# A change to a kernel

A Trainium2 kernel in Tile. Each change is traced through the code before it is run; then its result is given, and at the end why.

## The inputs

From the reference program:

~~~python
D_MODEL = 1024
BATCH = 1
SEQ = 256
DEPTH = 2
N_MIXERS = 2
N_SSM_LAYERS = (DEPTH + 1) // 2
N_ATTN_LAYERS = DEPTH // 2
SSM_WIDTH = D_MODEL
SSM_GROUP = 16
SSM_GROUPS = SSM_WIDTH // SSM_GROUP
SSM_STATE = 64
DT_MIN = 1e-3
DT_MAX = 1e-1
HEAD_DIM = 128
N_HEADS = D_MODEL // HEAD_DIM
ATTN_WIDTH = N_HEADS * HEAD_DIM
ROT_DIM = HEAD_DIM // 4
ROPE_THETA = 500000.0
MOBA_BLOCK = 256
MOBA_TOPK = 3
Q_CHUNK = 128
NORM_EPS = 1e-6
MLA_HEADS = 8
MLA_NOPE = 64
MLA_ROPE = 32
MLA_V = 64
MLA_Q_RANK = 256
MLA_KV_RANK = 128
Q_BLOCK = 128
CONV_CH = 512
CONV_WIDTH = 31
RET_HEADS = 4
RET_DK = 128
RET_DV = 256
RET_CHUNK = 128
FFN_HIDDEN = -(-8 * D_MODEL // (3 * 256)) * 256
N_BRANCH = 3
ROPE_BASE = 10000.0
EPS = 1e-6
IN_SPLITS = (MLA_Q_RANK, MLA_KV_RANK, MLA_ROPE, 2 * CONV_CH,
             RET_HEADS * RET_DK, RET_HEADS * RET_DK, RET_HEADS * RET_DV, RET_HEADS * RET_DV,
             N_BRANCH * D_MODEL)
_drawn_inputs = setup_inputs
def setup_inputs(seed=0):
    out = dict(first_inputs(seed))
    for name, value in second_inputs(seed + 1).items():
        if name != "x":
            out[name + "_2"] = value
    return out
def setup_inputs(seed=0):
    import zlib
    import numpy as np
    out = dict(_drawn_inputs(seed))
    spreads = {}
    factors = {'norm_g': 3.538,
     'ssm_a_re': 43.493,
     'ssm_b_glu': 8.0,
     'attn_q_gain': 8.0,
     'attn_k_gain': 8.0,
     'ln_ffn_post_2': 16.783,
     'mla_q_norm_2': 21.819,
     'mla_kv_norm_2': 8.0,
     'conv_ln_g_2': 22.512,
     'conv_ln_b_2': 23.856,
     'ret_gn_g_2': 27.552,
     'ln_mix_post_2': 8.0,
     'ln_ffn_pre_2': 3.658,
     'conv_b_dw_2': 8.0,
     'ret_decay_logits_2': 29.72}
    for name, (base, spread) in spreads.items():
        noise = np.random.default_rng([zlib.crc32(name.encode()), seed]).standard_normal(out[name].shape)
        drawn = base * np.exp(spread * noise) if base else spread * noise
        out[name] = __import__('jax').numpy.asarray(drawn.astype(out[name].dtype))
    for name, factor in factors.items():
        out[name] = (out[name] * factor).astype(out[name].dtype)
    return out
~~~

## The kernel

This version passes the check below. Parts that the changes do not touch are left out, as marked.

~~~python
from contextlib import ExitStack
from collections import deque
import itertools
import math
import numpy as np
import concourse.bass as bass
import concourse.tile as tile
from concourse import mybir
F32 = mybir.dt.float32
F32R = mybir.dt.float32r
I32 = mybir.dt.int32
AF = mybir.ActivationFunctionType
ALU = mybir.AluOpType
AX = mybir.AxisListType
PSUM = bass.MemoryType.PSUM
DRAM = bass.MemoryType.DRAM
EPS = 1e-6
TAPS = 3
AHEAD = 4
EARLY = 3
ORDER = "k1 z1 q0 k0 v0 z0 q1 v1".split()
RATES = [1, 1, 1, 1, 1, 1, 2, 2]
C = 512
KT = 2
TWO_PI_HI, TWO_PI_MID, TWO_PI_LO = 6.28125, 0.0019350051879882812, 3.019916050561733e-07
MAGIC = 12582912.0
def col_layout():
    off, n = {}, 0
    for name, w in (("norm_g", 16), ("mix_pre", 16), ("ffn_pre", 16), ("mcg", 6),
                    ("dw", 248), ("dwb", 8), ("cln_g", 8), ("cln_b", 8), ("b_glu", 8), ("d", 8)):
        off[name] = n
        n += w
    return off, n
def row_layout():
    off, n = {}, 0
    for name, w in (("q_gain", 128), ("k_gain", 128), ("decay", 16), ("inv_m", 16), ("inv_r", 64)):
        off[name] = n
        n += w
    return off, n
COL, NCOL = col_layout()
ROW, NROW = row_layout()
class Net:
    def __init__(self, ctx, tc, I):
        self.tc, self.nc, self.I = tc, tc.nc, I
        nc = self.nc
        pool = lambda name, bufs, **k: ctx.enter_context(tc.tile_pool(name=name, bufs=bufs, **k))
# ... lines 47 to 55 left out
        self.load_after = self.split_after = self.wi = None
        self.n = 0
    def stage(self, pages, temps, raws=0, halves=0):
        if getattr(self, "ctx0", None):
            self.ctx0.close()
        self.ctx0 = ExitStack()
        self.temps = temps
        self.wn, self.more = {}, {"raw": raws, "hi": halves, "lo": halves}
        self.bp = self.ctx0.enter_context(self.tc.tile_pool(name=self.nm("bp"), bufs=pages))
        self.sp = self.ctx0.enter_context(self.tc.tile_pool(name=self.nm("sp"), bufs=2))
    def xpage(self):
        return [self.xp.tile([128, 1024], F32, tag="x", name=self.nm("x")) for _ in range(2)]
    def nm(self, s):
        self.n += 1
        return f"{s}_{self.n}"
    def page(self, shape, name, dt=F32):
        assert int(np.prod(shape[1:])) <= 1024, shape
        return self.bp.tile(shape, dt, tag="q4", name=self.nm(name))
    def tmp(self, shape, tag, bufs=None, dt=F32):
        n = int(np.prod(shape[1:]))
        assert n <= 512, shape
        if n > 32:
            tag, bufs = "pg", self.temps
        elif n <= 8:
            tag, bufs = "t8", 32
        else:
            tag, bufs = "t32", 16
        return self.sp.tile(shape, dt, tag=tag, name=self.nm(tag), **({"bufs": bufs} if bufs else {}))
    def small(self):
        return self.sm.tile([128, C], F32, tag="sm", name=self.nm("sm"))
    def acc(self):
        return self.mm.tile([128, C], F32, tag="mm", name=self.nm("mm"))
    def pump(self):
        self.drain(self.soon)
        for _ in range(self.rate):
            if self.fill:
                self.fill.popleft()()
        for _ in range(self.rate2):
            if self.fill2:
                (self.fill2.popleft() or (lambda: None))()
    def drain(self, q):
        while q:
            q.popleft()()
# ... lines 99 to 112 left out
    def wbuf(self, tag):
        i = self.wn[tag] = self.wn.get(tag, -1) + 1
        more = self.more.get(tag, 0)
        pool, bufs = (self.wp, 4) if i % (4 + more) < 4 else (self.sp, more)
        return pool.tile([128, KT, C], F32 if tag == "raw" else F32R, tag=tag, name=self.nm(tag), bufs=bufs)
    def wtile(self, src, kn, nn, pre=True):
        if pre and self.pre:
            return self.pre.popleft()
        nc = self.nc
        raw, hi, lo = (self.wbuf(t) for t in ("raw", "hi", "lo"))
        r, h, l = raw[:, :kn, :nn], hi[:, :kn, :nn], lo[:, :kn, :nn]
        with self.tc.issue_after(self.load_after.ins) if self.load_after else ExitStack():
            nc.sync.dma_start(r, src.rearrange("(k p) n -> p k n", p=128))
        after = self.split_after
        if self.wi is not None:
            if self.wi >= EARLY:
                after = None, self.pn_split[1]
            self.wi += 1
            if self.wi == 12:
                self.wi = None
        with self.tc.issue_after(after[0].ins) if after and after[0] else ExitStack():
            nc.scalar.activation(h, r, AF.Copy)
        with self.tc.issue_after(after[1].ins) if after else ExitStack():
            self.last_lo = nc.vector.tensor_tensor(l, r, h.bitcast(F32), op=ALU.subtract)
        return hi, lo
    def mm3(self, out, xh, xl, wh, wl, first, last):
        nc = self.nc
        nc.tensor.matmul(out, xh, wh, start=first, stop=False)
        nc.tensor.matmul(out, xh, wl, start=False, stop=False)
        nc.tensor.matmul(out, xl, wh, start=False, stop=last)
    def gemm(self, xs, W, c0, ncols, evac, pts=None):
        KB = len(xs)
        pts = [self.acc(), self.acc()]
        for k0 in range(0, KB, KT):
# ... lines 147 to 157 left out
    def split(self, dh, dl, src, scale=None):
        nc = self.nc
        if scale is None:
            nc.scalar.activation(dh, src, AF.Copy)
            nc.vector.tensor_tensor(dl, src, dh.bitcast(F32), op=ALU.subtract)
        else:
            a = nc.scalar.activation(dh, src, AF.Copy if isinstance(scale, float) else AF.Identity, scale=scale)
            self.last_split = a, nc.vector.scalar_tensor_tensor(dl, src, scale, dh.bitcast(F32), op0=ALU.mult, op1=ALU.subtract)
    def transposed(self, t, row, pages, nb, gains=None, scale=None):
# ... lines 167 to 181 left out
    def pages(self, nb, name="xT"):
        return [(self.page([128, min(4, nb - b), 256], name + "h", F32R), self.page([128, min(4, nb - b), 256], name + "l", F32R))
                for b in range(0, nb, 4)]
    def blocks(self, pages):
        return [(h[:, b, :], l[:, b, :]) for h, l in pages for b in range(h.shape[1])]
# ... lines 187 to 205 left out
    def out_rows(self, xs, W, x, post, out=None):
        nc = self.nc
        KB = len(xs)
# ... lines 209 to 211 left out
        pts = [[self.acc(), self.acc()] for _ in range(2)]
        late = deque()
        def product(t, n, k0, kn, hi, lo):
            s = slice(t * 128, t * 128 + 128)
            for k in range(kn):
                xh, xl = xs[k0 + k]
                self.mm3(pts[t][n], xh[:, s], xl[:, s], hi[:, k, :], lo[:, k, :], k0 + k == 0, k0 + k == KB - 1)
        tiles = [(k0, n) for k0 in range(0, KB, KT) for n in range(2)]
        for i, (k0, n) in enumerate(tiles):
# ... lines 221 to 253 left out
    def rsqrt1(self, v):
        nc = self.nc
        ts, stt = nc.vector.tensor_scalar, nc.vector.scalar_tensor_tensor
        y, w, u, z, w2, r = (self.tmp([128, 1], "r1") for _ in range(6))
        ts(y.bitcast(I32), v.bitcast(I32), -0.5, 1597463007.0, op0=ALU.mult, op1=ALU.add)
        stt(w, y, v, y, op0=ALU.mult, op1=ALU.mult)
        stt(u, w, -10.0 / 3, w, op0=ALU.add, op1=ALU.mult)
        stt(z, u, 5.0, y, op0=ALU.add, op1=ALU.mult)
        stt(w2, z, v, z, op0=ALU.mult, op1=ALU.mult)
        stt(r, w2, -64.0 / 3, z, op0=ALU.add, op1=ALU.mult)
        return r
    def brow(self, src, n, tag):
        t = self.page([128, n], tag)
        self.nc.scalar.dma_start(t, src.to_broadcast([128, n]) if src.shape[0] == 1 else src)
        return t
    def consts(self):
        nc, I = self.nc, self.I
        first = self.cp.tile([128, 232], F32, name="first")
        nc.scalar.dma_start(first, I["c_first"])
        self.ident, self.g0, self.prm = first[:, :128], first[:, 128:136], first[:, 136:]
        self.col = self.cp.tile([128, NCOL], F32, name="colp")
        nc.scalar.dma_start(self.col, I["c_cols"])
    def consts2(self):
        nc, I = self.nc, self.I
        self.row = self.sp.tile([128, NROW], F32, tag="rowp", name="rowp", bufs=1)
        nc.scalar.dma_start(self.row, I["c_rows"].to_broadcast([128, NROW]))
        self.mask = self.sp.tile([128, 128], F32, tag="mask", name="mask", bufs=1)
        nc.scalar.dma_start(self.mask, I["c_mask"])
        self.rope1 = self.sp.tile([128, 2, 2, 16], F32, tag="rope1", name="rope1", bufs=1)
        nc.scalar.dma_start(self.rope1, I["c_rope1"])
    def colp(self, name, i, w):
        o = COL[name] + i * w
        return self.col[:, o:o + w]
    def rowp(self, name, w):
        o = ROW[name]
        return self.row[:, o:o + w]
    def sincos(self, out_c, out_s, ang, tag, after=None):
        nc = self.nc
        sh = list(ang.shape)
# ... lines 293 to 307 left out
    def tables2(self):
        nc, I = self.nc, self.I
        late = lambda: self.tc.issue_after(self.last_lo.ins)
        pos_i = self.sp.tile([128, 2], I32, tag="pos_i", name="pos_i", bufs=1)
        nc.scalar.dma_start(pos_i, I["positions_2"].rearrange("b (t p) -> p (b t)", p=128))
        pos = self.sp.tile([128, 2], F32, tag="pos", name="pos", bufs=1)
# ... lines 314 to 316 left out
        self.cs = self.sp.tile([128, 2, 2, 80], F32, tag="cs", name="cs", bufs=1)
# ... lines 318 to 338 left out
        self.lg = self.sp.tile([128, 16], F32, tag="lg", name="lg", bufs=1)
# ... lines 340 to 344 left out
        self.dist = self.sp.tile([128, 2, 2, 256], F32, tag="dist", name="dist", bufs=1)
# ... lines 346 to 350 left out
    def raw_tiles(self, W, c0, ncols, KB):
        return [W[k0 * 128:(k0 + KT) * 128, c0 + n0:c0 + n0 + C] for k0 in range(0, KB, KT) for n0 in range(0, ncols, C)]
    def load_raw(self):
        tag = ("raw", "hi", "lo")[self.raw_n % 3]
        self.raw_n += 1
        raw = self.wbuf(tag).bitcast(F32)
        self.nc.sync.dma_start(raw, self.todo.popleft().rearrange("(k p) n -> p k n", p=128))
        self.pre.append(raw)
    def gemm_raw(self, xs, ncols, evac, after=None):
        nc = self.nc
        pts = [self.acc() for _ in range(ncols // 256)]
        tiles = [(k0, n0) for k0 in range(0, len(xs), KT) for n0 in range(0, ncols, C)]
        def tile(k0, n0):
            def go(after=after):
                raw = self.pre.popleft()
                for b in range(4):
                    o = pts[n0 // 256 + b // 2][:, (b % 2) * 256:(b % 2) * 256 + 256]
                    for k in range(KT):
                        with self.tc.issue_after(after.ins) if after else ExitStack():
                            self.last_raw = nc.tensor.matmul(o, raw[:, k, b * 128:b * 128 + 128], xs[k0 + k], start=k0 + k == 0 and b % 2 == 0,
                                                             stop=k0 + k == len(xs) - 1, skip_group_check=True)
                if self.todo:
                    self.load_raw()
                self.pump()
                if (k0, n0) == tiles[-1]:
                    for b in range(ncols // 128):
                        evac(b, pts[b // 2][:, (b % 2) * 256:(b % 2) * 256 + 256])
            return go
        return [tile(*t) for t in tiles]
    def gemm_t(self, xs, W, c0, ncols, evac, order=None):
        KB = len(xs)
        nc = self.nc
        order = order or range(0, KB, KT)
        pts = [self.acc() for _ in range(ncols // 256)]
        for k0 in order:
            for n0 in range(0, ncols, C):
                hi, lo = self.wtile(W[k0 * 128:(k0 + KT) * 128, c0 + n0:c0 + n0 + C], KT, C)
                for b in range(4):
                    o = pts[n0 // 256 + b // 2][:, (b % 2) * 256:(b % 2) * 256 + 256]
                    for k in range(KT):
                        xh, xl = xs[k0 + k]
                        wh, wl = hi[:, k, b * 128:b * 128 + 128], lo[:, k, b * 128:b * 128 + 128]
                        first, last = k0 == order[0] and k == 0, k0 == order[-1] and k == KT - 1
                        nc.tensor.matmul(o, wh, xh, start=first and b % 2 == 0, stop=False, skip_group_check=True)
                        nc.tensor.matmul(o, wh, xl, start=False, stop=False, skip_group_check=True)
                        nc.tensor.matmul(o, wl, xh, start=False, stop=last, skip_group_check=True)
                self.pump()
        for b in range(ncols // 128):
            evac(b, pts[b // 2][:, (b % 2) * 256:(b % 2) * 256 + 256])
    def s5_params(self):
        nc = self.nc
# ... lines 402 to 404 left out
        mk = lambda n, k=1: self.sp.tile([128, k, 32], F32, tag="s5" + n, name="s5" + n, bufs=1)
# ... lines 406 to 426 left out
        pw = self.sp.tile([128, 3, 32, 5], F32, tag="s5pw", name="s5pw", bufs=1)
# ... lines 428 to 430 left out
        def neg(k, n):
            ts(pw[:, 0, :, k:k + n], pw[:, 2, :, k:k + n], -1.0, None, op0=ALU.mult)
        def times(out, a, n, re, im):
            sh = [128, 2, 32, n]
            m = [self.sp.tile(sh, F32, tag="s5m%d" % n, name=self.nm("s5m"), bufs=2) for _ in range(2)]
            tt(m[0], a[:, 1:3], re[:, None].to_broadcast(sh), op=ALU.mult)
            tt(m[1], a[:, 0:2], im[:, None].to_broadcast(sh), op=ALU.mult)
            tt(out, m[0], m[1], op=ALU.add)
        neg(1, 1)
        bc = lambda a, n: a.to_broadcast([128, 32, n])
        ts(nr, pw[:, 1, :, 1], -1.0, None, op0=ALU.add)
        for k, n in ((1, 1), (2, 2)):
            times(pw[:, 1:3, :, k + 1:k + 1 + n], pw[:, :, :, 1:1 + n], n, bc(pw[:, 1, :, k:k + 1], n), bc(pw[:, 2, :, k:k + 1], n))
            neg(k + 1, n)
        ni = pw[:, 2, :, 1]
# ... lines 446 to 452 left out
        pf = self.sp.tile([128, 2, 32, 4], F32, tag="s5pf", name="s5pf", bufs=1)
        times(pf, pw[:, :, :, 0:4], 4, bc(t1[:, 0, :, None], 4), bc(t1[:, 1, :, None], 4))
        ps = [self.sp.tile([128, 32, 4], F32, tag="s5ps", name="s5ps", bufs=2) for _ in range(2)]
        tt(ps[0], pf[:, 0], pf[:, 1], op=ALU.add)
        tt(ps[1], pw[:, 1, :, 1:5], pw[:, 2, :, 1:5], op=ALU.add)
        self.Pf, self.Pc = (pf[:, 0], pf[:, 1], ps[0]), (pw[:, 1, :, 1:5], pw[:, 2, :, 1:5], ps[1])
        self.a8 = self.sp.tile([128, 2, 64], F32, tag="s5a8", name="s5a8", bufs=1)
        self.Q = self.sp.tile([128, 3, 16, 32], F32, tag="s5Q", name="s5Q", bufs=1)
        for o in range(2):
            nc.scalar.activation(self.a8[:, o].rearrange("p (r a) -> p r a", r=2), pw[:, 1 - o:3 - o, :, 4], AF.Copy)
        nc.scalar.activation(self.Q[:, :, 0, :], pw[:, :, :, 4], AF.Copy)
        yield
    def s5_x(self, src, name):
        x = self.page([128, 2, 32, 16], name)
        self.nc.vector.tensor_tensor(x[:, 0], src[:, 1], src[:, 0], op=ALU.subtract)
        self.nc.vector.scalar_tensor_tensor(x[:, 1], src[:, 0], -1.0, src[:, 1], op0=ALU.mult, op1=ALU.subtract)
        return x
    def s5_pows(self):
        v, Q = self.nc.vector, self.Q
        for n in (1, 2, 4, 8):
            sh = [128, 2, n, 32]
            m = [self.sp.tile([128, 512], F32, tag="s5pr", name=self.nm("s5q"), bufs=2)[:, :64 * n].rearrange("p (o k a) -> p o k a", o=2, k=n)
                 for _ in range(2)]
            for i in range(2):
                for o in range(2):
                    v.tensor_tensor(m[i][:, o], Q[:, 1 - i + o, 0:n], Q[:, 1 + i, n - 1:n, :].to_broadcast([128, n, 32]), op=ALU.mult)
            v.tensor_tensor(Q[:, 1:3, n:2 * n], m[0], m[1], op=ALU.add)
            v.tensor_scalar(Q[:, 0, n:2 * n], Q[:, 2, n:2 * n], -1.0, None, op0=ALU.mult)
    def cprod(self, q, P, Z, Zx):
        s = slice(8 * q, 8 * q + 8)
        sh = [128, 8, 4, 16]
        pw = lambda a: a[:, s, :, None].to_broadcast(sh)
        zz = lambda a: a[:, s, None, :].to_broadcast(sh)
        k = [self.sp.tile(sh, F32, tag="cmv", name=self.nm("cm"), bufs=3) for _ in range(3)]
        tt = self.nc.vector.tensor_tensor
        tt(k[0], pw(P[2]), zz(Z[:, 0]), op=ALU.mult)
        tt(k[2], pw(P[1]), zz(Zx[:, 1]), op=ALU.mult)
        tt(k[1], pw(P[0]), zz(Zx[:, 0]), op=ALU.mult)
        return k
    def s5_w(self, q):
        k = self.cprod(q, self.Pf, self.bc[0], self.Bx)
        w = [self.ws[:, q, i] for i in range(2)]
        for i in range(2):
            self.nc.vector.tensor_tensor(w[i].rearrange("p a b -> p (a b)"), k[0].rearrange("p a b c -> p (a b c)"),
                                         k[2 - i].rearrange("p a b c -> p (a b c)"), op=ALU.add)
        return w
    def s5_wt(self, W, q, w, after):
        nc = self.nc
        for i in range(2):
            pt = self.small()
            with self.tc.issue_after(after.ins):
                for j in range(4):
                    nc.tensor.transpose(pt[:, j * 128:(j + 1) * 128], w[i][:, j], self.ident)
            nc.scalar.activation(W[i][q // 2][:, 4 * (q % 2):4 * (q % 2) + 4], pt.rearrange("p (j n) -> p j n", j=4), AF.Copy)
    def s5_c(self, cab, q):
        k = self.cprod(q, self.Pc, self.bc[1], self.Cx)
        s = slice(8 * (q % 2), 8 * (q % 2) + 8)
        for i in range(2):
            self.nc.scalar.activation(cab[i][q // 2][:, s, 0], self.bc[1][:, i, 8 * q:8 * q + 8], AF.Copy)
            self.last_c = self.nc.vector.tensor_tensor(cab[i][q // 2][:, s, 1:5], k[0], k[2 - i], op=ALU.add)
    def s5(self, x_in):
        nc, I = self.nc, self.I
        tt = nc.vector.tensor_tensor
        s5p = self.ctx0.enter_context(self.tc.tile_pool(name="s5p", bufs=1))
        dp = self.ctx0.enter_context(self.tc.tile_pool(name="s5d", bufs=1, space=DRAM))
        ud = dp.tile([1024, 256], F32, name="s5ud")
        kd = dp.tile([1024, 112], F32, name="s5kd")
        yd = dp.tile([1024, 256], F32, name="s5yd")
        x = self.xpage()
        for t in range(2):
            nc.sync.dma_start(x[t], x_in[t * 128:(t + 1) * 128, :])
        warm = self.sp.tile([128, 1], F32, tag="warm", name="warm", bufs=1)
        nc.gpsimd.memset(warm, 0.0)
# ... lines 526 to 528 left out
        self.todo = deque(self.raw_tiles(Win, 0, C, 8) + self.raw_tiles(Win, C, C, 8) + self.raw_tiles(Win, 2 * C, C, 8) + self.raw_tiles(Win, 3 * C, C, 8))
        self.bc = [self.page([128, 2, 32, 16], "s5bc") for _ in range(2)]
        for i in range(12):
            self.load_raw()
            if i in (0, 2):
                nc.sync.dma_start(self.bc[i // 2].rearrange("p r q c -> p (r q c)"), I["c_s5"][:, i // 2 * 1024:(i // 2 + 1) * 1024])
        hT = [self.page([128, 4, 256], "s5x") for _ in range(2)]
        xr = [self.page([128, 1024], "s5xr") for _ in range(2)]
# ... lines 537 to 546 left out
        for b in range(0, 8, 2):
            pt = self.small()
            for i in range(2):
                for t in range(2):
                    nc.tensor.transpose(pt[:, i * 256 + t * 128:i * 256 + t * 128 + 128], xr[t][:, (b + i) * 128:(b + i + 1) * 128], self.ident)
            for i in range(2):
                last = nc.scalar.activation(hT[(b + i) // 4][:, (b + i) % 4], pt[:, i * 256:(i + 1) * 256], AF.Identity, scale=g0[:, b + i:b + i + 1])
            if b == 0:
                with self.tc.issue_after(last.ins):
                    sincos()
        next(params)
        xs = [h[:, b] for h in hT for b in range(4)]
        zs = [self.xp.tile([128, 4, 256], F32, tag="x", name=self.nm("s5z")) for _ in range(2)]
        def ev_u(b, p):
            d = self.tmp([128, 4, 64], "s5u")
            nc.scalar.activation(d, p.rearrange("p (j t) -> p t j", t=4), AF.Copy)
            nc.sync.dma_start(ud[b * 128:(b + 1) * 128, :], d.rearrange("p t j -> p (t j)"))
        def ev_z(b, p):
            nc.scalar.activation(zs[b // 4][:, b % 4], p, AF.Copy)
        Bd = [self.page([128, 32, 32], "s5Bd") for _ in range(2)]
        zp = self.sp.tile([128, 48], F32, tag="s5zt", name="s5zt", bufs=1)
# ... lines 568 to 571 left out
        U = s5p.tile([128, 16, 2, 64], F32, name="s5U")
        uv = ud.rearrange("(q n c) (t j) -> q t c n j", q=2, c=16, t=4)
        nc.scalar.dma_start(kv[:, :, 0:48], zp[:, None, :].to_broadcast([128, 8, 48]))
        self.Bx = self.s5_x(self.bc[0], "s5Bx")
        self.ws = s5p.tile([128, 4 * 17 * 64], F32, tag="s5X", name="s5w")[:, :4096].rearrange("p (q i a b) -> p q i a b", q=4, i=2, a=4)
        ws = [self.s5_w(q) for q in range(4)]
        self.Cx = self.s5_x(self.bc[1], "s5Cx")
        cab = [[self.sp.tile([128, 16, 5, 16], F32, tag="s5cab", name=self.nm("s5cab"), bufs=4) for _ in range(2)] for _ in range(2)]
        for q in range(4):
            self.s5_c(cab, q)
        m16 = self.sp.tile([128, 16], F32, tag="s5m16", name="s5m16", bufs=1)
        dk = self.sp.tile([128, 8, 16], F32, tag="s5dk", name="s5dk", bufs=1)
        with self.tc.issue_after(self.last_c.ins):
            nc.vector.tensor_reduce(m16, self.ident.rearrange("p (b c) -> p c b", c=16), axis=AX.X, op=ALU.add)
            tt(dk, m16[:, None, :].to_broadcast([128, 8, 16]), self.colp("d", 0, 8)[:, :, None].to_broadcast([128, 8, 16]), op=ALU.mult)
            self.s5_pows()
        for q in range(4):
            for i in range(2):
                wv = ws[q][i].rearrange("p a (b n) -> p (a b) n", b=2)
                for g in range(2):
                    s = slice(g * 64, g * 64 + 64)
                    nc.scalar.activation(Bd[i][s, 8 * q:8 * q + 8, g * 16:g * 16 + 16], wv[s, :, 0:16], AF.Copy, scale=1.0 if i == 0 else -1.0)
        self.rate = 1
        for h in range(2):
            for go in self.gemm_raw(xs, 512, lambda b, p, h=h: ev_u(4 * h + b, p)):
                go()
            for t in range(4):
                r = h * 64 + (3 - t) * 16
                self.load_after = (nc.sync, nc.scalar)[t % 2].dma_start(U[r:r + 16].rearrange("p a g j -> p (a g) j"), uv[h, t])
        Wl = [[self.page([128, 8, 128], "s5W") for _ in range(2)] for _ in range(2)]
        for q in range(4):
            self.s5_wt(Wl, q, ws[q], self.last_raw)
        def taps():
            pt = self.small()
            for pg in range(8):
                for i in range(2):
                    for q4 in range(4):
                        pr = 2 * (4 * (pg % 4) + q4) + pg // 4
                        nc.tensor.matmul(pt[q4 * 32:q4 * 32 + 32, pg * 64:pg * 64 + 64], Bd[i][:, pr, :],
                                         cab[i][pr // 16][:, pr % 16, 0:4].rearrange("p l c -> p (l c)"),
                                         start=i == 0, stop=i == 1, skip_group_check=True, tile_position=(0, q4 * 32))
            K = self.tmp([128, 8, 64], "s5K")
            nc.scalar.activation(K, pt.rearrange("p (a n) -> p a n", a=8), AF.Copy)
            tt(K[:, :, 0:16], K[:, :, 0:16], dk, op=ALU.add)
            nc.scalar.dma_start(kv[:, :, 48:112], K)
            M = [self.page([128, 8, 2, 64], "s5M") for _ in range(2)]
            km = kd.rearrange("(q m c) n -> q c m n", q=2, c=16)
            for q in range(2):
                for t in range(4):
                    r = q * 64 + (3 - t) * 16
                    for h in range(2):
                        (nc.sync, nc.scalar)[h].dma_start(M[h][r:r + 16].rearrange("p a g n -> p (a g) n"), km[q][:, 16 * h:16 * h + 16, 48 - 16 * t:112 - 16 * t])
            return M
        X = s5p.tile([128, 4 * 17 * 64], F32, tag="s5X", name="s5X").rearrange("p (g s r a) -> p g s r a", g=4, s=17, r=2)
        nc.gpsimd.memset(X[:, 0, 0], 0.0)
        for q in range(2):
            r = slice(q * 64, q * 64 + 64)
            for h in range(2):
                for i in range(2):
                    pt = self.small()
                    for qq in range(8):
                        for g in range(2):
                            lx = nc.tensor.matmul(pt[g * 64:g * 64 + 64, qq * 64:qq * 64 + 64],
                                                  Wl[i][h][r, qq, g * 64:g * 64 + 64], U[r, 8 * h + qq, g, :],
                                                  start=True, stop=True, skip_group_check=True)
                    xo = X[:, :, 1:, i, 16 * h:16 * h + 16].rearrange("p g k (a q) -> p q a g k", q=2)[:, q]
                    nc.scalar.activation(xo, pt.rearrange("p (a g k) -> p a g k", a=8, g=4), AF.Copy, scale=1.0 if i == 0 else -1.0)
            if q == 0:
                M = taps()
        for k in range(1, 16):
            pr = self.sp.tile([128, 2, 4, 64], F32, tag="s5pr", name=self.nm("s5pr"), bufs=2)
            sh = [128, 4, 64]
            xp, xn = (X[:, :, s].rearrange("p g r a -> p g (r a)") for s in (k, k + 1))
            for o in range(2):
                tt(pr[:, o], self.a8[:, o, None, :].to_broadcast(sh), xp, op=ALU.mult)
            pv = pr.rearrange("p o g (r a) -> p r (o g) a", r=2)
            tt(pv[:, 0], pv[:, 0], pv[:, 1], op=ALU.add)
            xo = X[:, :, k + 1].rearrange("p g r a -> p r g a")
            tt(xo, pr[:, :, :, 0:32], xo, op=ALU.add)
        for g in range(1, 4):
            if g == 1:
# ... lines 653 to 655 left out
                for i in range(2):
                    tt(pr[o][:, i], self.Q[:, 1 - o + i], X[:, g, 0, i, None, :].to_broadcast([128, 16, 32]), op=ALU.mult)
            for o in range(2):
                tt(pr[o][:, 0], pr[o][:, 0], pr[o][:, 1], op=ALU.add)
                if g < 3:
                    tt(X[:, g + 1, 0, o], pr[o][:, 0, 15], X[:, g, 16, o], op=ALU.add)
            for o in range(2):
                xo = X[:, g, 1:16, o]
                ls = tt(xo, pr[o][:, 0, :15], xo, op=ALU.add)
                self.split_after = last, ls
        Y = [self.page([128, 8, 2, 64], "s5Y") for _ in range(2)]
        def inside(h):
            pts = [self.small(), self.small()]
            for d in range(2):
                for qq in range(8):
                    for q in range(2):
                        g = (q + d) % 2
                        r = slice(q * 64, q * 64 + 64)
                        nc.tensor.matmul(pts[g][r, qq * 64:qq * 64 + 64], M[h][r, qq, g, :], U[r, 8 * h + qq, g, :],
                                         start=True, stop=True, skip_group_check=True)
            for g in range(2):
                nc.scalar.activation(Y[h][:, :, g, :], pts[g].rearrange("p (q j) -> p q j", j=64), AF.Copy)
        self.fill2 += [None] * 2 + [lambda h=h: inside(h) for h in range(2)]
        zg = deque()
        for h in range(2):
            zg += self.gemm_raw(xs, 512, lambda b, p, h=h: ev_z(4 * h + b, p))
        for i in range(7):
            zg.popleft()(lx)
        self.drain(self.fill2)
        gT = self.pages(8, "s5g")
        gf = [self.page([128, 4, 4, 64], "s5gf") for _ in range(2)]
        yw = yd.rearrange("(b p) n -> p b n", p=128)
        yv = yd.rearrange("(q n c) (t j) -> q t c n j", q=2, c=16, t=4)
        for h in range(2):
            pts = [self.small(), self.small()]
            for q, qq, i, g in itertools.product(range(2), range(8), range(2), range(2)):
                pr = 2 * (8 * h + qq) + q
                r = slice(g * 64, g * 64 + 64)
                lc = nc.tensor.matmul(pts[g][q * 64:q * 64 + 64, qq * 64:qq * 64 + 64].rearrange("p (g k) -> p g k", g=4),
                                      cab[i][pr // 16][r, pr % 16, 1:5].rearrange("p l c -> p (l c)"), X[r, :, 0:16, i, pr],
                                      start=i == 0, stop=i == 1, skip_group_check=True)
            if zg:
                zg.popleft()(lc)
            if h == 0:
                order = (0, 4, 2, 6)
                Wg = I["ssm_w_glu"][0]
                for k0, n0 in list(itertools.product(order, (0, C)))[:4]:
                    self.pre.append(self.wtile(Wg[k0 * 128:(k0 + KT) * 128, n0:n0 + C], KT, C, False))
            for g in range(2):
                nc.vector.tensor_tensor(Y[h][:, :, g, :], pts[g].rearrange("p (q j) -> p q j", j=64), Y[h][:, :, g, :], op=ALU.add)
            for q in range(2):
                for t in range(4):
                    r = q * 64 + t * 16
                    nc.sync.dma_start(yv[q, t][:, 16 * h:16 * h + 16], Y[h][r:r + 16].rearrange("p a g j -> p (a g) j"))
            for b in (2 * h, 2 * h + 4):
                y = self.tmp([128, 2, 4, 64], "s5y")
                nc.sync.dma_start(y.rearrange("p b t j -> p b (t j)"), yw[:, b:b + 2])
                i = b % 4
                g = gf[b // 4][:, i:i + 2]
# ... lines 715 to 718 left out
                nat = lambda a: a[:, i:i + 2, :].rearrange("p b (j t) -> p b t j", t=4)
                lg = nc.scalar.activation(nat(gh), g, AF.Copy)
                ll = nc.vector.tensor_tensor(nat(gl), g, nat(gh).bitcast(F32), op=ALU.subtract)
        self.split_after = lg0, ll0
        mT = self.pages(8, "s5m")
        hb = self.sp.tile([128, 8], F32, tag="s5hb", name="s5hb", bufs=1)
        with self.tc.issue_after(last.ins):
            nc.vector.tensor_scalar(hb, self.colp("b_glu", 0, 8), 0.5, None, op0=ALU.mult)
        def ev_glu(b, p):
            th = self.tmp([128, 256], "s5th")
            nc.scalar.activation(th, p, AF.Tanh, bias=hb[:, b:b + 1], scale=0.5)
            m = self.tmp([128, 256], "s5mm")
            nc.vector.tensor_tensor(m.rearrange("p (j t) -> p t j", t=4), gf[b // 4][:, b % 4],
                                    zs[b // 4][:, b % 4].rearrange("p (j t) -> p t j", t=4), op=ALU.mult)
            nc.vector.scalar_tensor_tensor(m, zt[b // 4][:, b % 4], 1.0, m, op0=ALU.add, op1=ALU.mult)
            nc.vector.scalar_tensor_tensor(m, th, 1.0, m, op0=ALU.add, op1=ALU.mult)
            mh, ml = (a[:, b % 4, :] for a in mT[b // 4])
            self.split(mh, ml, m, 0.25)
        zt = [self.page([128, 4, 256], "s5zt") for _ in range(2)]
        def tanh(h):
            with self.tc.issue_after(lg.ins):
                nc.scalar.activation(zt[h], zs[h], AF.Tanh, scale=0.5)
        self.fill2 += [lambda h=h: tanh(h) for h in range(2)]
        self.gemm_t(self.blocks(gT), I["ssm_w_glu"][0], 0, 1024, ev_glu, order)
        self.load_after = self.split_after = None
        return self.out_rows(self.blocks(mT), I["ssm_w_out"][0], x, None)
    def mix(self, l, x):
        nc, I = self.nc, self.I
# ... lines 747 to 749 left out
        W = I["w_in_2"][l]
# ... lines 751 to 759 left out
        def ev_gate(n):
            def ev(t, p):
                gate[t, n] = self.tmp([128, C], "gate", 6)
                nc.scalar.activation(gate[t, n], p, AF.Tanh, scale=hf(t))
            return ev
        def ev_y(i, n):
            def ev(t, p):
                d = mg[t][:, n * C:(n + 1) * C]
                if i == 0:
                    nc.vector.scalar_tensor_tensor(d, gate[t, n], 1.0, p, op0=ALU.add, op1=ALU.mult)
                else:
                    y = self.tmp([128, C], "mg_y")
                    nc.vector.scalar_tensor_tensor(y, gate[t, n], 1.0, p, op0=ALU.add, op1=ALU.mult)
                    nc.vector.tensor_tensor(d, d, y, op=ALU.add)
                if i == 1:
                    self.soon.append(lambda: self.transposed(t, d, mT[n:n + 1], 4, None, 0.5))
            return ev
        for i in (0, 2, 1):
            for n in range(2):
                self.gemm(xs, W, 4512 + i * 1024 + n * C, C, ev_gate(n))
            self.drain(self.fill2 if i == 2 else self.fill if i == 1 else None)
            for n in range(2):
                self.gemm(self.blocks(branches[i][1]), branches[i][0], n * C, C, ev_y(i, n))
        return self.out_rows(self.blocks(mT), I["w_out_2"][l], x, I["ln_mix_post_2"][l:l + 1, :])
    def conv(self, l, xs, W, hf):
        nc = self.nc
        aT = self.sp.tile([128, 4, 286], F32, tag="aT", name=self.nm("aT"), bufs=1)
# ... lines 787 to 789 left out
        def ev_a(t, p):
            ar[t] = self.tmp([128, C], "cv_a")
            nc.scalar.activation(ar[t], p, AF.Identity, scale=hf(t))
        def ev_g(t, p):
            th = self.tmp([128, C], "cv_t")
            nc.scalar.activation(th, p, AF.Tanh, scale=hf(t))
            nc.vector.scalar_tensor_tensor(th, th, 1.0, ar[t], op0=ALU.add, op1=ALU.mult)
            def turn():
                pt = self.small()
                for b in range(4):
                    nc.tensor.transpose(pt[:, b * 128:(b + 1) * 128], th[:, b * 128:(b + 1) * 128], self.ident)
                nc.scalar.activation(aT[:, :, 15 + t * 128:143 + t * 128], pt.rearrange("p (b n) -> p b n", b=4), AF.Copy)
            turn()
        self.gemm(xs, W, 416, C, ev_a)
# ... lines 804 to 810 left out
        def tap(b, w0, w1):
            for w in range(w0, w1):
                src = aT[:, b, w:w + 256]
                sc = dw[:, b * 31 + w:b * 31 + w + 1]
                if w == 0:
                    nc.vector.tensor_scalar(cacc[:, b, :], src, sc, dwb[:, b:b + 1], op0=ALU.mult, op1=ALU.add)
                else:
                    nc.vector.scalar_tensor_tensor(cacc[:, b, :], src, sc, cacc[:, b, :], op0=ALU.mult, op1=ALU.add)
        def norm(t):
            pt = self.small()
            for b in range(4):
                nc.tensor.transpose(pt[:, b * 128:(b + 1) * 128], cacc[:, b, t * 128:t * 128 + 128], self.ident)
# ... lines 823 to 832 left out
        def silu(b2):
            hg, hb = self.tmp([128, 4], "cv_hg"), self.tmp([128, 4], "cv_hb")
            nc.vector.tensor_scalar(hg, lng, 0.5, None, op0=ALU.mult)
            nc.vector.tensor_scalar(hb, lnb, 0.5, None, op0=ALU.mult)
            pt = self.small()
            for b in range(2):
                for t in range(2):
# ... lines 840 to 871 left out
    def mla_in(self, l, xs, W, rstd):
        nc = self.nc
        cT = self.pages(3, "mcT")
        kpe = self.sp.tile([128, 2, 32], F32, tag="kpe", name=self.nm("kpe"), bufs=1)
# ... lines 876 to 897 left out
    def mla(self, l, parts):
        nc, I = self.nc, self.I
# ... lines 900 to 903 left out
        def ev_q(c0, nn):
            def ev(t, p):
                nc.scalar.activation(qr[t][:, c0:c0 + nn], p, AF.Identity, scale=qrs[:, t:t + 1])
            return ev
        def ev_kv(g):
            def ev(t, p):
                pv = p.rearrange("p (h d) -> p h d", h=4)
                k = krs[:, t:t + 1]
                nc.scalar.activation(kr[t][:, 4 * g:4 * g + 4, :64], pv[:, :, :64], AF.Identity, scale=k)
                nc.scalar.activation(vr[:, t, 4 * g:4 * g + 4, :], pv[:, :, 64:], AF.Identity, scale=k)
            return ev
# ... lines 915 to 921 left out
        scale = 96.0 ** -0.5
        rsum = self.sp.tile([128, 2, 8], F32, tag="m_sum", name=self.nm("m_sum"), bufs=1)
        po, o, pTs = {}, {}, {}
        def rows(t):
            q4 = qr[t].rearrange("p (h d) -> p h d", h=8)
            co = self.cs[:, 0, t, None, :16].to_broadcast([128, 8, 16])
            si = self.cs[:, 1, t, None, :16].to_broadcast([128, 8, 16])
            self.rope_rows(q4[:, :, 64:80], q4[:, :, 80:96], q4[:, :, 64:80], q4[:, :, 80:96], co, si, "mr")
            nc.scalar.activation(kr[t][:, :, 64:], kpe[:, t, None, :].to_broadcast([128, 8, 32]), AF.Copy)
        def turn(t, g):
            q4 = qr[t].rearrange("p (h d) -> p h d", h=8)
            for src, dst in ((kr[t], kT), (q4, qT)):
                pt = self.small()
                for h in range(4):
                    nc.tensor.transpose(pt[:96, h * 128:(h + 1) * 128], src[:, 4 * g + h, :], self.ident)
                nc.scalar.activation(dst[g][:, :, t * 128:t * 128 + 128],
                                     pt[:96].rearrange("p (h n) -> p h n", h=4), AF.Copy)
        def score(h):
            ps = self.small()
            for t in range(2):
                nc.tensor.matmul(ps[:, t * 256:(t + 1) * 256], qT[h // 4][:, h % 4, t * 128:t * 128 + 128], kT[h // 4][:, h % 4, :], start=True, stop=True)
            mx = self.tmp([128, 2], "m_mx")
            nc.vector.tensor_reduce(mx, ps.rearrange("p (t k) -> p t k", t=2), axis=AX.X, op=ALU.max)
            nc.vector.tensor_scalar(mx, mx, -scale, None, op0=ALU.mult)
            pr = self.tmp([128, 2, 256], "m_p")
            for t in range(2):
                nc.scalar.activation(pr[:, t, :], ps[:, t * 256:(t + 1) * 256], AF.Exp, bias=mx[:, t:t + 1], scale=scale,
                                     accum_out=rsum[:, t, h:h + 1])
            pTs[h] = pr
# ... lines 951 to 992 left out
    def retention(self, l, xs, W, rstd, half, gn):
        nc, I = self.nc, self.I
# ... lines 995 to 998 left out
        def ev_qk(dst, f):
            def ev(t, p):
                cr = self.sp.tile([128, 2, 64], F32, tag="rcr", name=self.nm("rcr"), bufs=2)
# ... lines 1002 to 1006 left out
                def turn():
                    pt = self.small()
                    for h in range(4):
                        nc.tensor.transpose(pt[:, h * 128:(h + 1) * 128], r[:, h, :], self.ident)
                    nc.scalar.activation(dst[:, :, t * 128:t * 128 + 128], pt.rearrange("p (h n) -> p h n", h=4), AF.Copy)
# ... lines 1012 to 1015 left out
        def ev_v(n):
            def ev(t, p):
                nc.scalar.activation(vr[t][:, n * C:(n + 1) * C], p, AF.Identity, scale=rstd[:, t:t + 1])
            return ev
        def ev_g(n):
            def ev(t, p):
                s = slice(n * C, (n + 1) * C)
                th = self.tmp([128, C], "r_th")
                nc.scalar.activation(th, p, AF.Tanh, scale=half[:, t:t + 1])
                nc.vector.scalar_tensor_tensor(gs[t][:, s], th, 1.0, p, op0=ALU.add, op1=ALU.mult)
                nc.vector.tensor_tensor(gs[t][:, s], gs[t][:, s], gn[:, s], op=ALU.mult)
            return ev
        P, pos, on, mv = {}, {}, {}, {}
        retT = self.pages(8)
        def score(h):
            o = l * 8 + h
            p = self.tmp([128, 2, 256], "r_P")
            nc.vector.tensor_scalar(p, self.dist[:, 0], self.lg[:, o:o + 1], None, op0=ALU.mult)
            nc.vector.scalar_tensor_tensor(p, self.dist[:, 1], self.lg[:, o + 4:o + 5], p, op0=ALU.mult, op1=ALU.add)
            nc.scalar.activation(p, p, AF.Exp)
            ps = self.small()
            for m in range(2):
                nc.tensor.matmul(ps[:, m * 256:(m + 1) * 256], kT[:, h, m * 128:m * 128 + 128], qT[:, h, :], start=True, stop=True)
            nc.vector.tensor_tensor(p, ps.rearrange("p (m n) -> p m n", m=2), p, op=ALU.mult)
            P[h] = p
# ... lines 1041 to 1081 left out
    def moba(self, x):
        nc, I = self.nc, self.I
        hT, rstd, half = self.prenorm(x, self.colp("norm_g", 1, 8))
        xs = self.blocks(hT)
        W = I["attn_w_in"][0]
        T = {name: [self.page([128, 4, 256], "a" + name + "T") for _ in range(2)] for name in ("q", "k")}
# ... lines 1088 to 1103 left out
                def turn():
                    pt = self.small()
                    for h in range(4):
                        nc.tensor.transpose(pt[:, h * 128:(h + 1) * 128], r[:, h], self.ident)
                    nc.scalar.activation(T[name][n][:, :, t * 128:t * 128 + 128],
                                         pt.rearrange("p (h n) -> p h n", h=4), AF.Copy)
# ... lines 1110 to 1114 left out
        on = [self.page([128, 1024], "a_o") for _ in range(2)]
        def ev_v(n):
            def ev(t, p):
                nc.scalar.activation(vr[t][:, n * C:(n + 1) * C], p, AF.Identity, scale=rstd[:, t:t + 1])
            return ev
        def ev_z(n):
            def ev(t, p):
                s = slice(n * C, (n + 1) * C)
                th = self.tmp([128, C], "r_th")
                nc.scalar.activation(th, p, AF.Tanh, scale=half[:, t:t + 1])
                nc.vector.scalar_tensor_tensor(zs[t][:, s], th, 1.0, p, op0=ALU.add, op1=ALU.mult)
            return ev
        scale = 128.0 ** -0.5
        rsum = self.sp.tile([128, 2, 8], F32, tag="m_sum", name=self.nm("a_sum"), bufs=1)
# ... lines 1129 to 1144 left out
        def turn(h):
            pt = self.small()
            for i in range(3):
                nc.tensor.transpose(pt[:, i * 128:(i + 1) * 128], pr[h][:, i], self.ident)
            pT[h] = self.tmp([128, 3, 128], "a_pT")
            nc.scalar.activation(pT[h], pt[:, :384].rearrange("p (k t) -> p k t", k=3), AF.Copy)
# ... lines 1151 to 1167 left out
        def out(n, t):
            s = slice(n * C, (n + 1) * C)
            nc.vector.tensor_tensor(on[t][:, s], on[t][:, s], zs[t][:, s], op=ALU.mult)
            self.transposed(t, on[t][:, s], oT[n:n + 1], 4)
        f = self.fill2
        oT = self.pages(8)
        def scores(n):
            h = 4 * n
            return [lambda: score(h), lambda: score(h + 1), lambda: (score(h + 2), turn(h)), lambda: (score(h + 3), turn(h + 1)),
                    lambda: turn(h + 2), lambda: turn(h + 3)]
        def after(n, fn):
            return [lambda t=t: fn(n, t) for t in range(2)]
        col = lambda i, n: i * 1024 + n * C
        wait = [(("q0", "k0"), scores(0)), (("q1", "k1"), scores(1)), (("q0", "k0", "v0"), after(0, value)), (("q0", "k0", "v0", "z0"), after(0, out)),
                (("q1", "k1", "v1"), after(1, value)), (("q1", "k1", "v1", "z1"), after(1, out))]
        done = set()
        for i, g in enumerate(ORDER):
# ... lines 1185 to 1190 left out
            done.add(g)
            for w in list(wait):
                if done.issuperset(w[0]):
                    f += w[1]
# ... lines 1195 to 1198 left out
        nc, I = self.nc, self.I
# ... lines 1200 to 1207 left out
            def ev_g(t, p, sg=sg, nn=nn):
                sg[t] = self.tmp([128, C], "ff_g", 3)
                nc.scalar.activation(sg[t][:, :nn], p, AF.Silu, scale=rstd[:, t:t + 1])
            def ev_u(t, p, sg=sg, nn=nn, nb=nb, fp=fp):
                f = self.tmp([128, C], "ff_f", 2)
                nc.vector.scalar_tensor_tensor(f[:, :nn], p, rstd[:, t:t + 1], sg[t][:, :nn], op0=ALU.mult, op1=ALU.mult)
                self.soon.append(lambda: self.transposed(t, f, fp, nb))
# ... lines 1215 to 1218 left out
def _cols(a, w):
    a = np.asarray(a).reshape(-1, w, 128)
    return a.transpose(2, 0, 1).reshape(128, -1)
# ... lines 1222 to 1248 left out
_WEIGHTS = ["norm_g", "ssm_w_in", "ssm_w_glu", "ssm_w_out", "attn_w_in", "attn_w_out", "positions_2", "ln_mix_post_2", "ln_ffn_post_2",
            "ret_gn_g_2", "w_in_2", "mla_w_uq_2", "mla_w_ukv_2", "mla_w_o_2", "conv_w_pw_2", "ret_w_o_2", "w_out_2",
            "ffn_w_gate_2", "ffn_w_up_2", "ffn_w_down_2"]
def network(ctx, tc, I, x_in, out):
    net = Net(ctx, tc, I)
    net.stage(15, 4)
    net.consts()
    x = net.s5(x_in[0])
    net.stage(20, 10, 0, 2)
    net.consts2()
    x = net.moba(x)
    for l in range(2):
        x = net.mix(l, x)
        x = net.ffn(l, x, out[0] if l else None)
    net.ctx0.close()
def kernel(**inputs):
# ... lines 1265 to 1268 left out
    arrays, I = {}, {}
    for name, a in host.items():
        a = np.ascontiguousarray(a)
        arrays["in_" + name] = a
        I[name] = nc.dram_tensor("in_" + name, a.shape, mybir.dt.from_np(a.dtype), kind="ExternalInput").ap()
    out = nc.dram_tensor("out_0", (1, 256, 1024), F32, kind="ExternalOutput").ap()
# ... lines 1275 to 1279 left out
~~~

## The check

Each version is built for the chip and then run in the instruction-level simulator with its race detector on. The run must end, and the outputs must be finite and agree with the reference within bounds. A version can fail by a data race, a semaphore race, a deadlock, NaN or inf, wrong values, a read of memory that it has not written, or a refusal by the build. The simulator fills memory that was never written with NaN and refuses most reads of bytes that still belong to an earlier tile. Tile gives a tile its slot at its first write; tiles of one tag take their slots in the order in which the code first writes them, while other ready work may be reordered; a deadlock over slots is found when the kernel is built. The race detector takes semaphore waits and drains, with what follows from them, as order. Queue order serves between TensorE's matmuls and transposes, except in the row-tile case below; on another engine it does not order a compute instruction's write after an earlier compute instruction's read, whatever the distance. It also counts as data races, when nothing orders them, two engines on one PSUM bank and 32-partition quadrant, reads included; two matmuls from different row tiles of one tiling mode into one bank and quadrant; and two Pool instructions in which different Q7 cores both read or both write the same 16 partitions, the cores being counted from each operand's start partition. A wait on an engine's compute instruction covers its earlier compute instructions. Most reads of SBUF or PSUM bytes last written under another tensor's name are refused, padding included.

## Change 1, to the kernel above

~~~diff
--- before.py
+++ after.py
@@ -504,11 +504,12 @@
                 for j in range(4):
                     nc.tensor.transpose(pt[:, j * 128:(j + 1) * 128], w[i][:, j], self.ident)
             nc.scalar.activation(W[i][q // 2][:, 4 * (q % 2):4 * (q % 2) + 4], pt.rearrange("p (j n) -> p j n", j=4), AF.Copy)
-    def s5_c(self, cab, q):
+    def s5_c(self, cab, q, after):
         k = self.cprod(q, self.Pc, self.bc[1], self.Cx)
         s = slice(8 * (q % 2), 8 * (q % 2) + 8)
         for i in range(2):
-            self.nc.scalar.activation(cab[i][q // 2][:, s, 0], self.bc[1][:, i, 8 * q:8 * q + 8], AF.Copy)
+            with self.tc.issue_after(after.ins):
+                self.nc.scalar.activation(cab[i][q // 2][:, s, 0], self.bc[1][:, i, 8 * q:8 * q + 8], AF.Copy)
             self.last_c = self.nc.vector.tensor_tensor(cab[i][q // 2][:, s, 1:5], k[0], k[2 - i], op=ALU.add)
     def s5(self, x_in):
         nc, I = self.nc, self.I
@@ -578,7 +579,7 @@
         self.Cx = self.s5_x(self.bc[1], "s5Cx")
         cab = [[self.sp.tile([128, 16, 5, 16], F32, tag="s5cab", name=self.nm("s5cab"), bufs=4) for _ in range(2)] for _ in range(2)]
         for q in range(4):
-            self.s5_c(cab, q)
+            self.s5_c(cab, q, last)
         m16 = self.sp.tile([128, 16], F32, tag="s5m16", name="s5m16", bufs=1)
         dk = self.sp.tile([128, 8, 16], F32, tag="s5dk", name="s5dk", bufs=1)
         with self.tc.issue_after(self.last_c.ins):
@@ -597,7 +598,7 @@
                 go()
             for t in range(4):
                 r = h * 64 + (3 - t) * 16
-                self.load_after = (nc.sync, nc.scalar)[t % 2].dma_start(U[r:r + 16].rearrange("p a g j -> p (a g) j"), uv[h, t])
+                self.load_after = nc.sync.dma_start(U[r:r + 16].rearrange("p a g j -> p (a g) j"), uv[h, t])
         Wl = [[self.page([128, 8, 128], "s5W") for _ in range(2)] for _ in range(2)]
         for q in range(4):
             self.s5_wt(Wl, q, ws[q], self.last_raw)
@@ -620,7 +621,7 @@
                 for t in range(4):
                     r = q * 64 + (3 - t) * 16
                     for h in range(2):
-                        (nc.sync, nc.scalar)[h].dma_start(M[h][r:r + 16].rearrange("p a g n -> p (a g) n"), km[q][:, 16 * h:16 * h + 16, 48 - 16 * t:112 - 16 * t])
+                        nc.sync.dma_start(M[h][r:r + 16].rearrange("p a g n -> p (a g) n"), km[q][:, 16 * h:16 * h + 16, 48 - 16 * t:112 - 16 * t])
             return M
         X = s5p.tile([128, 4 * 17 * 64], F32, tag="s5X", name="s5X").rearrange("p (g s r a) -> p g s r a", g=4, s=17, r=2)
         nc.gpsimd.memset(X[:, 0, 0], 0.0)
@@ -635,7 +636,7 @@
                                                   Wl[i][h][r, qq, g * 64:g * 64 + 64], U[r, 8 * h + qq, g, :],
                                                   start=True, stop=True, skip_group_check=True)
                     xo = X[:, :, 1:, i, 16 * h:16 * h + 16].rearrange("p g k (a q) -> p q a g k", q=2)[:, q]
-                    nc.scalar.activation(xo, pt.rearrange("p (a g k) -> p a g k", a=8, g=4), AF.Copy, scale=1.0 if i == 0 else -1.0)
+                    lxa = nc.scalar.activation(xo, pt.rearrange("p (a g k) -> p a g k", a=8, g=4), AF.Copy, scale=1.0 if i == 0 else -1.0)
             if q == 0:
                 M = taps()
         for k in range(1, 16):
@@ -662,19 +663,18 @@
             for o in range(2):
                 xo = X[:, g, 1:16, o]
                 ls = tt(xo, pr[o][:, 0, :15], xo, op=ALU.add)
-                self.split_after = last, ls
+                self.split_after = lxa, ls
         Y = [self.page([128, 8, 2, 64], "s5Y") for _ in range(2)]
+        yp = {}
         def inside(h):
-            pts = [self.small(), self.small()]
+            yp[h] = [self.small(), self.small()]
             for d in range(2):
                 for qq in range(8):
                     for q in range(2):
                         g = (q + d) % 2
                         r = slice(q * 64, q * 64 + 64)
-                        nc.tensor.matmul(pts[g][r, qq * 64:qq * 64 + 64], M[h][r, qq, g, :], U[r, 8 * h + qq, g, :],
-                                         start=True, stop=True, skip_group_check=True)
-            for g in range(2):
-                nc.scalar.activation(Y[h][:, :, g, :], pts[g].rearrange("p (q j) -> p q j", j=64), AF.Copy)
+                        nc.tensor.matmul(yp[h][g][r, qq * 64:qq * 64 + 64], M[h][r, qq, g, :], U[r, 8 * h + qq, g, :],
+                                         start=True, stop=False, skip_group_check=True)
         self.fill2 += [None] * 2 + [lambda h=h: inside(h) for h in range(2)]
         zg = deque()
         for h in range(2):
@@ -687,22 +687,22 @@
         yw = yd.rearrange("(b p) n -> p b n", p=128)
         yv = yd.rearrange("(q n c) (t j) -> q t c n j", q=2, c=16, t=4)
         for h in range(2):
-            pts = [self.small(), self.small()]
+            pts = yp[h]
             for q, qq, i, g in itertools.product(range(2), range(8), range(2), range(2)):
                 pr = 2 * (8 * h + qq) + q
                 r = slice(g * 64, g * 64 + 64)
                 lc = nc.tensor.matmul(pts[g][q * 64:q * 64 + 64, qq * 64:qq * 64 + 64].rearrange("p (g k) -> p g k", g=4),
                                       cab[i][pr // 16][r, pr % 16, 1:5].rearrange("p l c -> p (l c)"), X[r, :, 0:16, i, pr],
-                                      start=i == 0, stop=i == 1, skip_group_check=True)
+                                      start=False, stop=i == 1, skip_group_check=True)
             if zg:
                 zg.popleft()(lc)
             if h == 0:
                 order = (0, 4, 2, 6)
                 Wg = I["ssm_w_glu"][0]
-                for k0, n0 in list(itertools.product(order, (0, C)))[:4]:
+                for k0, n0 in list(itertools.product(order, (0, C)))[:3]:
                     self.pre.append(self.wtile(Wg[k0 * 128:(k0 + KT) * 128, n0:n0 + C], KT, C, False))
             for g in range(2):
-                nc.vector.tensor_tensor(Y[h][:, :, g, :], pts[g].rearrange("p (q j) -> p q j", j=64), Y[h][:, :, g, :], op=ALU.add)
+                nc.scalar.activation(Y[h][:, :, g, :], pts[g].rearrange("p (q j) -> p q j", j=64), AF.Copy)
             for q in range(2):
                 for t in range(4):
                     r = q * 64 + t * 16
~~~

### Trace

1. The hunks in order.
   - `s5_c` takes `after` and places its Copy into `cab[...][:, s, 0]` behind `last` on ScalarE.
   - The `U` loads and the `M` loads move wholly to `nc.sync`, and `load_after` becomes a sync instruction.
   - The copy out of PSUM into `X` is named `lxa`, and `split_after` becomes `lxa, ls`.
   - `inside(h)` keeps its two `sm` tiles in `yp[h]`, uses `stop=False`, and no longer copies them to `Y`.
   - The `X` products take `pts = yp[h]` with `start=False`.
   - The early GLU weight tiles go from four to three.
   - The VectorE add into `Y` becomes a ScalarE Copy from `pts[g]`.

2. `s5_c` hunk. `last` is the final ScalarE activation into `hT`, created in the `for b in range(0, 8, 2)` loop before any `s5_c` call. Does it depend on `cab`? It reads `pt` (transposes of `xr`) and `g0`, neither of which comes from `cab`. The edge points backward in code on one engine, and the first reader of `cab` is `taps`, much later. Closed.

3. DMA hunks. `U[r:r+16]` reads `ud`, written by the `ev_u` DMAs on sync. For h=0 the four row starts are 48, 32, 16, 0; for h=1 they are 112, 96, 80, 64. All 128 rows are still written before `lx` reads `U`. `M[h]` gets the same eight row blocks from `kd`. `load_after` is used only in `wtile`, whose loads are sync DMAs traced after the `U` loads, so the edge again points backward. `load_raw` does not use it. The dependencies on `ud` and `kd` are by tile and do not depend on the issuing queue. Closed.

4. Early tiles. `order` is (0, 4, 2, 6). The list is now (0,0), (0,512), (4,0). `gemm_t` walks `k0` then `n0` in the same order, takes three from `self.pre`, and calls `wtile` for (4,512) and the remaining four. Is `pre` otherwise empty? `todo` has 4 x 4 = 16 raw tiles: 12 are loaded at first and 4 during the first four trips, while 8 trips of `u` and 8 of `zg` pop 16. The last `zg` trip pops inside h=0 before the early list is filled. Pairing holds.

5. `split_after = lxa, ls`. `lxa` is bound on every trip of the q, h, i loops, its last being q=1, h=1, i=1. It is a ScalarE instruction and `ls` a VectorE one, matching the two edges in `wtile`. Closed.

6. Slots of `sm`. `yp[0]` and `yp[1]` hold four one-bank tiles until the copies to `Y`. The size of that pool is in the left-out lines of `__init__`, so no slot verdict is formed. No printed `small()` call falls between `inside(1)` and the h loop.

7. New ScalarE Copy. It reads fp32 PSUM and writes fp32 SBUF, both legal. The two g trips fill `Y[h]` before the `yv` DMAs read it, under the same name. Closed.

8. Which array tiles write each bank? In `inside`, the operands sit on rows `q*64` and the output on partitions `q*64`. With g=(q+d)%2:
   - d=0, q=0: bank `yp[h][0]`, partitions 0-63, row tile 0.
   - d=0, q=1: bank `yp[h][1]`, partitions 64-127, row tile 64.
   - d=1, q=0: bank `yp[h][1]`, partitions 0-63, row tile 0.
   - d=1, q=1: bank `yp[h][0]`, partitions 64-127, row tile 64.

   Each bank half sees one row tile.

9. The `X` products read rows `g*64` and write `pts[g][q*64:...]`. `cab` gives K=64 and M=4*16=64, and `M` gives K=64 and M=64, so both are in the 64x64 mode. First trips with q=0, qq=0, i=0:
   - g=0: bank 0, partitions 0-63, row tile 0, the same as `inside`.
   - g=1: bank 1, partitions 0-63, row tile 64, while `inside` wrote that half from row tile 0.

   With q=1, g=0 is the mirror case: partitions 64-127 from row tile 0 against row tile 64. A middle trip (q=0, qq=4, g=1) conflicts likewise. The last (q=1, qq=7, i=1, g=1) agrees. Formerly the two sets had separate tiles, with a ScalarE read before any slot reuse.

10. Does anything order the two sets? The Trainium skill's PSUM page states that two TensorE writes from different row tiles into one bank and quadrant collide, and software must synchronise them. Tile leaves two TensorE instructions with queue order only, which the check does not accept across row tiles. A path through another engine would need a wait on `inside`'s last write to that bank half or on a later matmul, followed by a PE wait on that engine.
    - `X`: VectorE wrote it after ScalarE copied the `lx` tiles. Those waits cover `lx`, which is traced before `inside`.
    - `cab`: written long before.
    - `ev_z` on ScalarE waits on later `zg` matmuls, yet the first `X` products read nothing from `zs`, and the VectorE chain on `X` reads none of it.
    - Raw loads: `todo` is empty by then (step 4), so no DMA returns a later PE wait.
    - The old ScalarE read of the `inside` tiles is gone.

    The printed lines give no such order, so the pair is a bank race.

11. Written bits, separately. For h=0, bank 0, partitions 0-63, `inside` issues `start=True` at columns 0, 64, ..., 448. By the PSUM page, each such matmul clears the bits of the whole 2 KiB bank on both quadrants it writes. After qq=7 only columns 448-511 have bits set. The `X` product at qq=0, i=0 has `start=False`, finds clear bits and overwrites, and i=1 then adds. The `M·U` term is lost for qq=0..6 and kept only for qq=7. The result is finite and wrong in seven eighths of `Y`. `skip_group_check=True` leaves this unreported.

12. Two faults stand. The lost term appears only when outputs are compared at the end. The unordered writes from row tiles 0 and 64 into `yp[0][1]`, partitions 0-63, are met in the run at the first `X` products with g=1. The forecast is a data race on a PSUM bank, with wrong values behind it should some unseen wait order the pair.

Verdict before the run: it fails with a data race (chance of passing: 2 in 100).

### Result

The version failed with a data race.

~~~text
PsumBankConflict: PSUM bank conflict (core 0): PE WRITE(sm_147_919) and the earlier PE WRITE(sm_147_919) both use PSUM bank 6, partitions 0-31, and nothing orders them: the earlier instruction is PE instruction #391 and engine PE is only synchronized with PE instructions through #304. PSUM collision: two Tensor Engine matmuls from different row tiles (stationary operands at SBUF partitions 0 and 64, tiling mode 64x64) write the same PSUM bank quadrant (partitions 0-63 and 0-63) without ordering. The PE array runs different row tiles of one tiling mode concurrently; on trn2 this is NRT error 1004 (PSUM_COLLISION) at 4 or more fp32 columns per matmul and silently wrong sums at 1-2 columns.
Prior Instruction I-950 :  PE Matmult out=[dt.float32@sm_147_919_set+448:[[512, 64], [1, 64]]] in=[dt.float32@s5U_248_set+960:[[2048, 64], [1, 64]], dt.float32@s5M_113_688_set+960:[[1024, 64], [1, 64]]] start_tensor_calc=True stop_tensor_calc=False tile_size=(64, 64) tile_position=(0, 0) 
Current Instruction I-1029 :  PE Matmult out=[dt.float32@sm_147_919_set:[[512, 64], [1, 64]]] in=[dt.float32@s5X_545_set+278528:[[4352, 64], [1088, 4], [64, 16]], dt.float32@s5cab_55_289_set+81936:[[1280, 64], [1, 64]]] start_tensor_calc=False stop_tensor_calc=False tile_size=(64, 64) tile_position=(64, 0) 
~~~

## Trying a fix

Steps 9 and 10 found this: `sm_147` is `yp[0][1]`, I-950 is `inside(0)` at qq=7 from row tile 0, I-1029 the first g=1 `X` product from row tile 64. PE needs a wait covering #391. Step 11's start flags need mending too.

~~~diff
--- before.py
+++ after.py
@@ -675,5 +675,7 @@
                         r = slice(q * 64, q * 64 + 64)
                         nc.tensor.matmul(yp[h][g][r, qq * 64:qq * 64 + 64], M[h][r, qq, g, :], U[r, 8 * h + qq, g, :],
-                                         start=True, stop=False, skip_group_check=True)
+                                         start=qq == 0, stop=True, skip_group_check=True)
+            for g in range(2):
+                nc.scalar.activation(Y[h][:, :, g, 0], yp[h][g].rearrange("p (q j) -> p q j", j=64)[:, :, 0], AF.Copy)
         self.fill2 += [None] * 2 + [lambda h=h: inside(h) for h in range(2)]
         zg = deque()
~~~

Each ScalarE read touches every product's block, so it waits for `inside`, and the `X` products wait for that read: both row tiles are ordered. One start per bank half leaves later columns to overwrite once, after which `X` adds. The eight values written to `Y` are replaced by the final Copy. No tile is added, and `Y` is again first written in `inside`. The main risk is the simulator's view of a group continued after `stop=True`. Chance of passing: 84 in 100.

The patched version passed the check.

The run confirms that the two row tiles are now ordered and that the outputs agree; the patched version was not run on a chip. It cures the fault, though array-tile pairs that already agreed now wait as well. It returns two small ScalarE reads per `h`. The forecast's "The eight values" holds per read and partition. The order and `start=qq == 0` were not tested apart.

## Why change 1 failed

Rule (the message and the Trainium skill's PSUM page): two row tiles of one tiling mode writing one bank and quadrant need real ordering, which queue order does not give. In the kernel before change 1, separate `pts` tiles in each block, and a ScalarE Copy of the first set, protected these lines.

On a chip the collision needs overlap in time; with at least the 32 products of `inside(1)` between, it is unclear (not run). By the PSUM page's bit rule the failing version would give wrong sums there anyway (not run).

The trace in hindsight. Steps 8 to 10 decided it, and the message confirms the pair, the 64x64 mode and the missing order. The recount agrees: 16 raw tiles and 16 pops, 3+1+4=8 GLU tiles, eight row blocks per `M[h]`.

Step 11's second fault, repeated `start=True` clearing the bank's bits, follows from the PSUM page, but no run showed it alone. The patched version does not have it: `start=qq == 0` clears once per bank half. Step 6 left the `sm` pool size open because `__init__` is left out; the run reached the `X` products, so no slot deadlock stopped the build.

To carry over. When two matmul groups are merged into one PSUM accumulation, compare the row tile of every write per bank and quadrant, and look for a semaphore wait or a drain that orders the writes from different row tiles. Also count the `start=True` matmuls per bank and quadrant, since each clears the bits of the whole bank there.
